# A change to a kernel

A Trainium2 kernel in raw Bass. Each change is traced through the code before it is run; then its result is given, and at the end why.

## The inputs

From the reference program:

~~~python
D_MODEL = 1024
BATCH = 1
SEQ = 512
DEPTH = 1
GRID_W = 64
HEAD_DIM = 64
ATTN_HEADS = 8
ATTN_KV_HEADS = 2
ATTN_GROUP = ATTN_HEADS // ATTN_KV_HEADS
ROPE_THETA = 10000.0
Q_BLOCK = 128
HGRN_HEADS = 8
HGRN_KEY_DIM = 64
HGRN_VAL_DIM = 64
HGRN_CHUNK = 32
ATTN_WIDTH = ATTN_HEADS * HEAD_DIM
KV_WIDTH = ATTN_KV_HEADS * HEAD_DIM
HGRN_KW = HGRN_HEADS * HGRN_KEY_DIM
HGRN_VW = HGRN_HEADS * HGRN_VAL_DIM
D_FF = 2816
NORM_EPS = 1e-6
IN_SPLITS = (ATTN_WIDTH, KV_WIDTH, KV_WIDTH, HGRN_KW, HGRN_KW, HGRN_KW, HGRN_VW, HGRN_VW, D_MODEL, D_MODEL)
IN_WIDTH = 3 * KV_WIDTH + ATTN_WIDTH - KV_WIDTH + 3 * HGRN_KW + 2 * HGRN_VW + 2 * D_MODEL
kernel_name = "hybrid_gqa_axial_hgrn2_macaron"
_drawn_inputs = setup_inputs
def setup_inputs(seed: int = 0) -> dict:
    key = jax.random.key(seed)
    ks = jax.random.split(key, 20)
    f32 = jnp.float32
    def w(k, shape, fan_in):
        return jax.random.normal(k, shape, f32) * (fan_in ** -0.5)
    def gain(k, shape):
        return 1.0 + 0.02 * jax.random.normal(k, shape, f32)
    return {
        "x": jax.random.normal(ks[0], (BATCH, SEQ, D_MODEL), f32),
        "ffn1_norm_g": gain(ks[1], (DEPTH, D_MODEL)),
        "ffn1_w_gate": w(ks[2], (DEPTH, D_MODEL, D_FF), D_MODEL),
        "ffn1_w_up": w(ks[3], (DEPTH, D_MODEL, D_FF), D_MODEL),
        "ffn1_w_down": w(ks[4], (DEPTH, D_FF, D_MODEL), D_FF),
        "mix_norm_g": gain(ks[5], (DEPTH, D_MODEL)),
        "w_in": w(ks[6], (DEPTH, D_MODEL, IN_WIDTH), D_MODEL),
        "q_norm_g": gain(ks[7], (DEPTH, HEAD_DIM)),
        "k_norm_g": gain(ks[8], (DEPTH, HEAD_DIM)),
        "hgrn_lb_logits": 0.1 * jax.random.normal(ks[9], (2, DEPTH + 1, HGRN_KW), f32),
        "hgrn_out_norm_g": gain(ks[10], (DEPTH, HGRN_VW)),
        "w_branch_attn": w(ks[11], (DEPTH, ATTN_WIDTH, D_MODEL), ATTN_WIDTH),
        "w_branch_hgrn": w(ks[12], (DEPTH, HGRN_VW, D_MODEL), HGRN_VW),
        "w_out": w(ks[13], (DEPTH, D_MODEL, D_MODEL), D_MODEL),
        "ffn2_norm_g": gain(ks[14], (DEPTH, D_MODEL)),
        "ffn2_w_gate": w(ks[15], (DEPTH, D_MODEL, D_FF), D_MODEL),
        "ffn2_w_up": w(ks[16], (DEPTH, D_MODEL, D_FF), D_MODEL),
        "ffn2_w_down": w(ks[17], (DEPTH, D_FF, D_MODEL), D_FF),
        "final_norm_g": gain(ks[18], (D_MODEL,)),
    }
def setup_inputs(seed=0):
    import zlib
    import numpy as np
    out = dict(_drawn_inputs(seed))
    spreads = {}
    factors = {'ffn1_norm_g': 5.869,
     'mix_norm_g': 5.759,
     'q_norm_g': 8.0,
     'k_norm_g': 8.0,
     'hgrn_lb_logits': 8.0,
     'hgrn_out_norm_g': 8.0,
     'ffn2_norm_g': 7.548,
     'final_norm_g': 2.91}
    for name, (base, spread) in spreads.items():
        noise = np.random.default_rng([zlib.crc32(name.encode()), seed]).standard_normal(out[name].shape)
        drawn = base * np.exp(spread * noise) if base else spread * noise
        out[name] = __import__('jax').numpy.asarray(drawn.astype(out[name].dtype))
    for name, factor in factors.items():
        out[name] = (out[name] * factor).astype(out[name].dtype)
    return out
~~~

## The kernel

This version passes the check below. Parts that the changes do not touch are left out, as marked.

~~~python
from contextlib import ExitStack
import numpy as np
import concourse.bass as bass
from concourse import mybir
F32 = mybir.dt.float32
F32R = mybir.dt.float32r
I32 = mybir.dt.int32
U32 = mybir.dt.uint32
ALU = mybir.AluOpType
ACT = mybir.ActivationFunctionType
AX = mybir.AxisListType
P = 128
D, S, FF = 1024, 512, 2816
HD = 64
NH, NKV = 8, 2
HH = 8
CHUNK = 32
SUPER = 2 * CHUNK
NSUP = S // SUPER
EPS = 1e-6
ROOT_D = D ** -0.5
KT = D // P
FT = FF // P
ST = S // P
# ... lines 25 to 27 left out
PAIRS = HH // 2
# ... lines 29 to 46 left out
TILES = 2 * PAIRS
SCRATCH = 2048
ITEMS = 4 * ST
MIX_CONSTS = [("cos", S), ("sin", S), ("keep", S), ("mask", 2 * P), ("head_mean", P)]
MIX_COLS = sum(w for _, w in MIX_CONSTS)
def build(nc, xT_in, up1, down1, proj, gates, branch, wout, up2, down2, mix_const, small_const, gains, gain_row, lb_logits, x_spill, out):
    with ExitStack() as ctx:
        def sb(name, shape, dt=F32):
            return ctx.enter_context(nc.sbuf_tensor(name, shape, dt))
        def sem(name):
            return ctx.enter_context(nc.semaphore(name))
# ... lines 58 to 67 left out
        tok_sum = sb("tok_sum", [P, ST, 2])
        tok_b, tok_v, tok_y, tok_t = (sb(n, [P, ST]) for n in ("tok_b", "tok_v", "tok_y", "tok_t"))
# ... lines 70 to 72 left out
        xT = sb("xT", [P, KT, S])
# ... lines 74 to 84 left out
        def at(name, kib, shape, dt=F32):
            n = 4 * int(np.prod(shape[1:]))
            assert kib * 1024 + n <= REGION, name
            return nc.alloc_sbuf_tensor_at(name, shape, dt, offset=region_at + int(kib * 1024))
        assert ffn_words * 4 <= 88 * 1024
        g_hi, g_lo = at("g_hi", 0, [P, FT, S], F32R), at("g_lo", 44, [P, FT, S], F32R)
        rs_t = at("rs_t", 94, [P, S])
        gn, sg, un = at("gn", 88, [P, S]), at("sg", 90, [P, S]), at("un", 92, [P, S])
        x_tok = at("x_tok", 94, [P, ST, D])
        out_gain = xT[:, 0:2, :].rearrange("p a b -> p (a b)")
        forget = at("forget", 0, [P, HH, S])
        yb = at("yb", 0, [P, 2 * PAIRS, S], F32R)
        ya_hi, ya_lo = at("ya_hi", 16, [P, 4, S], F32R), at("ya_lo", 24, [P, 4, S], F32R)
        hq, hgate = at("hq", 32, [P, 4, S]), at("hgate", 40, [P, 4, S])
        v_h = at("v_h", 48, [P, ST, S])
        consts = at("consts", 56, [P, MIX_COLS])
# ... lines 101 to 105 left out
        qk = at("qk", 64, [P, 5, S])
        v_a = at("v_a", 74, [P, ST, P])
        prob = at("prob", 76, [P, 2, S])
        prob_t = at("prob_t", 80, [P, 2, ST, P])
        q_cos = prob
        q_swap = [at("q_swap0", 16, [P, S]), at("q_swap1", 18, [P, S])]
        v_tmp = at("v_tmp", 85, [P, S])
# ... lines 113 to 119 stand in the diff
        v_exp = [at("v_exp0", 88, [P, ST, HD, 2]), at("v_exp1", 80, [P, ST, HD, 2])]
        kq_far = at("kq_far", 82, [P, NSUP, 2, CHUNK])
        state = [at("state0", 84, [P, HD, NSUP]), at("state1", 86, [P, HD, NSUP])]
        sc_m = [at("sc_m0", 96, [P, 2, S]), at("sc_m1", 100, [P, 2, S])]
        decay = [at("decay0", 104, [P, S])[:], at("decay1", 106, [P, S])[:]]
        spare = at("spare", 108, [P, 1, S])
        o_ms, o_rs = at("o_ms", 92, [P, S]), at("o_rs", 94, [P, S])
        o_t = at("o_t", 56, [P, S])
        o_u = at("o_u", 58, [P, S])
        m_hi, m_lo = at("m_hi", 66, [P, KT, S], F32R), at("m_lo", 48, [P, KT, S], F32R)
        places = {"x": xT, "hq": hq, "hgate": hgate, "spare": spare, "k_in0": k_in[0][:].unsqueeze(1),
                  "k_in1": k_in[1][:].unsqueeze(1)}
        gate_at = [places[name][:, n, :] for name, n in GATE_PLACES]
        ps = ctx.enter_context(nc.psum_tensor("ps", [P, 8, S], F32))
        UP_BANKS, RES_BANKS, MEAN_BANK, Y_BANKS = (0, 2), 4, 6, (6, 7)
        XT_BANKS, TOK_BANKS = (4, 5, 7), (4, 0)
        raw_loaded = [sem(f"raw_loaded{i}") for i in range(RAW_SLOTS)]
        x_loaded = [sem(f"x_loaded{n}") for n in range(KT)]
        const_loaded, small_loaded, mix_loaded = sem("const_loaded"), sem("small_loaded"), sem("mix_loaded")
        hi_done, lo_done, unit_done = sem("hi_done"), sem("lo_done"), sem("unit_done")
        x_done, sq_done, sum_done = sem("x_done"), sem("sq_done"), sem("sum_done")
        hh_done, h_done, mean_done = sem("hh_done"), sem("h_done"), sem("mean_done")
        rv_done, rln_done, ry_done, rs_done = sem("rv_done"), sem("rln_done"), sem("ry_done"), sem("rs_done")
        gate_read, up_read, sig_done = sem("gate_read"), sem("up_read"), sem("sig_done")
        prod_done, act_done, ghi_done, glo_done = sem("prod_done"), sem("act_done"), sem("ghi_done"), sem("glo_done")
        dve_seq, act_seq, pool_seq = sem("dve_seq"), sem("act_seq"), sem("pool_seq")
        lb_loaded, lb_exp, lb_ready = sem("lb_loaded"), sem("lb_exp"), sem("lb_ready")
        proj_read = sem("proj_read")
        vt_done, vn_done = sem("vt_done"), sem("vn_done")
        qsq_done, qms_done, qeps_done, qr_done = sem("qsq_done"), sem("qms_done"), sem("qeps_done"), sem("qr_done")
        cos_done = sem("cos_done")
        qn_done, rope_done = sem("qn_done"), sem("rope_done")
        qswap_done = [sem(f"qswap_done{i}") for i in range(2)]
        s_done, nm_done, p_done, pt_done = sem("s_done"), sem("nm_done"), sem("p_done"), sem("pt_done")
        pta_done, ptb_done, pv_done = sem("pta_done"), sem("ptb_done"), sem("pv_done")
        inv_done, pn_done, yahi_done, yalo_done = sem("inv_done"), sem("pn_done"), sem("yahi_done"), sem("yalo_done")
        fs_done, sl_done, sil_done = sem("fs_done"), sem("sl_done"), sem("sil_done")
        k_done, lf_done, b_done = sem("k_done"), sem("lf_done"), sem("b_done")
        d1_done, d3_done = sem("d1_done"), sem("d3_done")
        fd_done, fac_done, kfar_done, qfar_done = sem("fd_done"), sem("fac_done"), sem("kfar_done"), sem("qfar_done")
        e5_done = sem("e5_done")
        e1_done, e2_done, e3_done, e4_done = sem("e1_done"), sem("e2_done"), sem("e3_done"), sem("e4_done")
        qs_done, ks_done, ke_done, qe_done = sem("qs_done"), sem("ks_done"), sem("ke_done"), sem("qe_done")
# ... lines 163 to 168 stand in the diff
        br_read, m_done, mhi_done, mlo_done = sem("br_read"), sem("m_done"), sem("mhi_done"), sem("mlo_done")
        xt_done, xtok_done, grow_loaded = sem("xt_done"), sem("xtok_done"), sem("grow_loaded")
        tok_done, res_done, tsq_done, tgain_done = sem("tok_done"), sem("res_done"), sem("tsq_done"), sem("tgain_done")
        tv_done, tln_done, ty_done, trs_done = sem("tv_done"), sem("tln_done"), sem("ty_done"), sem("trs_done")
        out_dve, out_act, out_stored = sem("out_dve"), sem("out_act"), sem("out_stored")
        part_loaded = [[sem(f"part_loaded{i}{h}") for i in range(2)] for h in range(3)]
        first_hi, first_lo, warm_ready = sem("first_hi"), sem("first_lo"), sem("warm_ready")
# ... lines 176 to 181 stand in the diff
        def _(sp):
            def x_part(n):
                sp.dma_start(xT[:, n, :], xT_in[:, n, :]).then_inc(x_loaded[n], 16)
            def weight_part(i, h):
                part = slice(PART * h, PART * (h + 1))
# ... lines 187 to 203 left out
            for name, count, width in STREAMS:
                if name == "proj":
# ... lines 206 to 216 left out
                    continue
# ... lines 218 to 222 left out
            for t in range(ST):
                if t < ST - 1:
# ... lines 225 to 228 left out
            sp.wait_ge(out_stored, 16 * 2 * ST)
        @block.gpsimd
        def _(pool):
            nc.gpsimd.memset(g_lo[:, 0, :].bitcast(F32), 0.0).then_inc(warm_ready, 1)
            def accumulate(first, a):
                pool.wait_ge(sq_done, a + 1)
                if first:
# ... lines 236 to 244 left out
            for masked in sc_m:
# ... lines 246 to 252 left out
            supers = lambda t: t.rearrange("p (n c) -> p n c", c=SUPER)
            def key(u):
                pool.wait_ge(fs_done, u + 1)
                if u == 0:
                    pool.wait_ge(s_done, 2 * ITEMS)
                if u >= 2:
                    pool.wait_ge(ks_done, u - 1)
                nc.gpsimd.tensor_scalar(k_in[u % 2][:], forget[:, u, :], lb_minus_one[:, u:u + 1], one_minus_lb[:, u:u + 1],
                                        ALU.mult, ALU.add).then_inc(k_done, 1)
            def to_end(u):
                pool.wait_ge(b_done, u + 1)
                if u == 0:
# ... lines 265 to 271 stand in the diff
            def query(u):
                pool.wait_ge(e1_done, u + 1)
                pool.wait_ge(sil_done, u // 2 + 1)
                nc.gpsimd.tensor_tensor(q_sc[:], q_sc[:], hq[:, u // 2, :], ALU.mult).then_inc(qs_done, 1)
                pool.wait_ge(qs_done, u + 1)
                pool.wait_ge(fac_done, u + 1)
                late = 1 - u % 2
                nc.gpsimd.tensor_tensor(kq_far[:, :, late, :], supers(q_sc[:])[:, :, CHUNK * late:CHUNK * (late + 1)],
                                        fac[:, u % 2, :, late].unsqueeze(2).to_broadcast([P, NSUP, CHUNK]), ALU.mult).then_inc(qfar_done, 1)
# ... lines 281 to 283 left out
            def values(p):
                if p:
                    pool.wait_ge(con_done, 2 * p)
                else:
                    pool.wait_ge(vn_done, 5)
                    pool.wait_ge(sil_done, HH)
                    pool.wait_ge(pv_done, ITEMS)
                shape = [P, ST, HD, 2]
                for a in range(2):
                    h = 2 * p + a
# ... lines 294 to 301 stand in the diff
            values(0)
            to_end(1)
            for u in range(TILES - 1):
                query(u + 1)
                key_to_end(u + 1)
                if u + 2 < TILES:
                    key(u + 2)
                if u % 2:
                    values(u // 2 + 1)
                if u + 2 < TILES:
# ... lines 312 to 316 left out
            for t in range(ST):
# ... lines 318 to 320 left out
        def _(act):
# ... lines 322 to 325 left out
            act.dma_start(xT[:, 1, :], xT_in[:, 1, :]).then_inc(x_loaded[1], 16)
            act.dma_start(raw[:, 0, PART:2 * PART], up1[0, :, PART:2 * PART]).then_inc(part_loaded[1][0], 16)
            act.dma_start(xT[:, 3, :], xT_in[:, 3, :]).then_inc(x_loaded[3], 16)
            act.sem_inc(unit_done, W_CREDIT)
            act.sem_inc(hi_done, FIRST_UNITS)
            def split_hi(cst, it=0, width=None):
# ... lines 332 to 337 left out
                A(w_hi[:, cst % 4, 0:width], raw[:, cst % 2, 0:width], ACT.Copy).then_inc(hi_done, 1)
            def x_tile(r, it, q, split):
# ... lines 340 to 343 left out
                A(sq[:], xT[:, n, :], ACT.Square).then_inc(sq_done, 1)
                if split:
                    A(h_hi[:, n, :], xT[:, n, :], ACT.Copy,
                      scale=gain[:, bass.ds(8 * r + n, 1)]).then_inc(hh_done, 1)
            def x_to_tokens(groups):
                for g in groups:
                    act.wait_ge(xt_done, g + 1)
                    A(x_tok[:, g // 2, S * (g % 2):S * (g % 2 + 1)], ps[:, XT_BANKS[g % 3], :], ACT.Copy).then_inc(xtok_done, 1)
            def down_tokens():
# ... lines 353 to 356 left out
                for t in range(ST):
                    act.wait_ge(res_done, t + 1)
                    A(xT[:, 2 + t, :], x_tok[:, t, 0:S], ACT.Square, scale=ROOT_D, accum_out=tok_sum[:, t, 0:1]).then_inc(tsq_done, 1)
                    for u in range(FT // 2 + 3 * t, min(FT, FT // 2 + 3 * t + 3)):
                        split_hi(base + u + AHEAD)
                for t in range(ST):
                    act.wait_ge(res_done, ST + t + 1)
# ... lines 364 to 367 left out
                    act.wait_ge(tsq_done, ST + t + 1)
# ... lines 369 to 373 left out
                    A(x_tok[:, t, 0:S], x_tok[:, t, 0:S], ACT.Copy, scale=tok_y[:, t:t + 1]).then_inc(out_act, 1)
                act.wait_ge(out_act, ST)
                act.dma_start(out[ST - 1, :, 0:S], x_tok[:, ST - 1, 0:S]).then_inc(out_stored, 16)
            def rms_estimate(m):
                act.wait_ge(mean_done, m + 1)
                A(sq[:], ps[:, MEAN_BANK, :], ACT.Copy, scale=1.0 / D, bias=EPS).then_inc(rv_done, 1)
# ... lines 380 to 431 left out
            for n in range(KT):
                act.wait_ge(x_loaded[n], 16)
                A(h_hi[:, n, :], xT[:, n, :], ACT.Copy, scale=gain[:, n:n + 1]).then_inc(hh_done, 1)
                if n in PART_BEHIND:
                    first_parts(PART_BEHIND.index(n) + 1)
            for n in range(KT):
                if n >= 3:
                    act.wait_ge(sum_done, n - 1)
                A((sq, un)[n % 2][:] if n else sq_sum[:], xT[:, n, :], ACT.Square).then_inc(sq_done, 1)
# ... lines 441 to 443 left out
            def prob_t_copy(q):
                act.wait_ge(pt_done, 2 * q + 1)
                if q:
                    act.wait_ge(pv_done, q)
                A(prob_t[:, 0, :, :].rearrange("p a b -> p (a b)"), ps[:, 4, :], ACT.Copy).then_inc(pta_done, 1)
            def exp_scores(q):
                for a in range(2):
                    act.wait_ge(nm_done, 2 * q + 1 + a)
                    if q:
                        act.wait_ge(pt_done, 2 * q - 1 + a)
                    A(prob[:, a, :], ps[:, 2 + a, :], ACT.Exp, bias=neg_max[:, q, a:a + 1],
                      accum_out=prob_sum[:, q, a:a + 1]).then_inc(p_done, 1)
            def normalize_probs(q):
                act.wait_ge(inv_done, q + 1)
                for a in range(2):
                    A(prob[:, a, :], prob[:, a, :], ACT.Copy, scale=inv_sum[:, q, a:a + 1]).then_inc(pn_done, 1)
            def y_hi(t):
                act.wait_ge(pv_done, 4 * t + 4)
                A(ya_hi[:, t, :], ps[:, Y_BANKS[t % 2], :], ACT.Copy).then_inc(yahi_done, 1)
            def sigmoids():
                act.wait_ge(proj_read, len(PROJ) + BANK_CREDIT)
                for j in range(HH):
                    A(forget[:, j, :], forget[:, j, :], ACT.Sigmoid).then_inc(fs_done, 1)
                    if j >= 4:
                        act.wait_ge(sil_done, j - 3)
                    A(silu_tmp[j % 4][:], (hq, hgate)[j // 4][:, j % 4, :], ACT.Sigmoid).then_inc(sl_done, 1)
# ... lines 470 to 472 left out
            act.dma_start(x_spill, xT[:]).then_inc(spilled, 16)
            nc.scalar.preload_act_table_set("natural_log_exp_and_others")
            base = BASE["proj"]
            for i, (kind, t) in enumerate(PROJ):
# ... lines 477 to 479 left out
                if 3 <= i <= 7:
# ... lines 481 to 484 left out
                    A(q_ms[:], ps[:, 4, :], ACT.Copy, bias=EPS).then_inc(qeps_done, 1)
# ... lines 486 to 489 left out
                if 0 <= i - FIRST_ITEM - 1 < ITEMS:
# ... lines 491 to 495 left out
                if kind in ("ak", "aq"):
# ... lines 497 to 500 left out
                    A(q_sq[:], qk[:, m, :], ACT.Square).then_inc(qsq_done, 1)
                w = V_TILES.get(i - 1)
                if w is not None:
                    act.wait_ge(vt_done, w + 1)
                    vt = ps[:, 7, :].rearrange("p (a b) -> p a b", b=P)
                    A(v_a[:] if w == 0 else v_h[:, :, P * (w - 1):P * w], vt, ACT.Copy).then_inc(vn_done, 1)
# ... lines 507 to 511 left out
                if 0 <= q < ITEMS:
# ... lines 513 to 515 left out
                act.wait_ge(k_done, u + 1)
                A(forget[:, u, :], forget[:, u, :], ACT.Ln, bias=lb[:, u:u + 1], scale=one_minus_lb[:, u:u + 1]).then_inc(lf_done, 1)
            def exponentials(u):
                act.wait_ge(d1_done, u + 1)
                if u == 0:
                    act.wait_ge(pv_done, ITEMS)
# ... lines 522 to 528 stand in the diff
                act.wait_ge(fd_done, u + 1)
                A(fac[:, u % 2, :, :], fac[:, u % 2, :, :], ACT.Exp).then_inc(fac_done, 1)
                n = slice(first, first + NSUP - 1)
                ends = b[:].rearrange("p (n c) -> p n c", c=SUPER)[:, n, end]
                A(decay[u % 2].rearrange("p (e n) -> p e n", n=NSUP)[:, :, n],
                  ends.unsqueeze(1).to_broadcast([P, HD, NSUP - 1]), ACT.Exp).then_inc(e5_done, 1)
# ... lines 535 to 540 left out
            def norm_exp(t):
                act.wait_ge(oms_done, t + 1)
                A(o_ms[:], ps[:, 6, :], ACT.Copy, bias=EPS).then_inc(oeps_done, 1)
                act.wait_ge(oeps_done, t + 1)
                A(o_rs[:], o_ms[:], ACT.Ln).then_inc(act_seq, 1)
                act.wait_ge(act_seq, 5 + t + 1)
                A(o_rs[:], o_rs[:], ACT.Exp, scale=-0.5).then_inc(or_done, 1)
            def yb_hi(t):
                act.wait_ge(on_done, t + 1)
                A(yb[:, 2 * t, :], o_u[:], ACT.Copy).then_inc(ybhi_done, 1)
            def keys_to_sbuf(u):
                act.wait_ge(kt_done, u + 1)
                if u:
                    act.wait_ge(con_done, u)
                A(k_nat[:], ps[:, 6, :], ACT.Copy).then_inc(kn_done, 1)
            def outputs_to_sbuf(t):
# ... lines 557 to 564 stand in the diff
            split_hi(gate_base + g0 + AHEAD)
            split_hi(gate_base + g1 + AHEAD)
            exponentials(0)
            log_f(1)
            y_hi(3)
            for g in GATES_SILU:
# ... lines 571 to 573 left out
            for u in range(TILES):
                for g in GATES_TILE[u][:1]:
                    split_hi(gate_base + g + AHEAD)
                if u + 2 < TILES:
# ... lines 578 to 580 left out
                if u + 1 < TILES:
# ... lines 582 to 584 left out
                if u + 2 < TILES:
# ... lines 586 to 595 left out
            for n in range(KT):
# ... lines 597 to 602 left out
                A(m_hi[:, n, :], gate_at[2 * n], ACT.Copy).then_inc(mhi_done, 1)
                if n == 4:
                    act.wait_ge(mlo_done, 4)
                    act.wait_ge(spilled, 16)
                    act.dma_start(xT[:], x_spill).then_inc(x_back, 16)
# ... lines 608 to 618 left out
        def _(dve):
            V = nc.vector
            seq = [0]
            def link(ins):
                seq[0] += 1
                ins.then_inc(dve_seq, 1)
                dve.wait_ge(dve_seq, seq[0])
            def tt(out, a, b, op):
                return V.tensor_tensor(out, a, b, op)
# ... lines 628 to 652 left out
            def residual(r, it, q, done, factor):
                n = 2 * it + q
                dve.wait_ge(unit_done, done)
                stt(xT[:, n, :], ps[:, RES_BANKS + q % 2, :], factor, xT[:, n, :], ALU.mult, ALU.add).then_inc(x_done, 1)
# ... lines 657 to 732 left out
            def first_parts(h):
                part = slice(PART * h, PART * (h + 1))
                for i in range(FIRST_UNITS):
                    dve.wait_ge(first_hi, FIRST_UNITS * h + i + 1)
                    tt(w_lo[:, i, part], raw[:, i, part], w_hi[:, i, part].bitcast(F32), ALU.subtract).then_inc(first_lo, 1)
            def first_sum(n):
                dve.wait_ge(sq_done, n + 1)
                dve.wait_ge(sum_done, n)
                tt(sq_sum[:], sq_sum[:], (sq, un)[n % 2][:], ALU.add).then_inc(sum_done, 1)
# ... lines 742 to 753 left out
            def y_lo(t):
                dve.wait_ge(yahi_done, t + 1)
                tt(ya_lo[:, t, :], ps[:, Y_BANKS[t % 2], :], ya_hi[:, t, :].bitcast(F32), ALU.subtract).then_inc(yalo_done, 1)
# ... lines 757 to 759 left out
            def attention_step(q):
                if 0 <= q - 1 < ITEMS:
                    dve.wait_ge(pt_done, 2 * q)
# ... lines 763 to 767 left out
            def lower_bound():
# ... lines 769 to 771 left out
                tt(lbt[:, 1, :], lbl[:, 1, :], lb[:], ALU.subtract).then_inc(lb_ready, 1)
# ... lines 773 to 779 left out
            def silu(j):
                dve.wait_ge(sl_done, j + 1)
                dst = (hq, hgate)[j // 4][:, j % 4, :]
                tt(dst, dst, silu_tmp[j % 4][:], ALU.mult).then_inc(sil_done, 1)
            base = BASE["proj"]
            for i, (kind, t) in enumerate(PROJ):
# ... lines 786 to 794 left out
                if 0 <= i - FIRST_ITEM - 1 < ITEMS:
# ... lines 796 to 806 left out
                dst = {"av": v_tmp[:], "hi": v_tmp[:], "ak": qk[:, 0, :], "aq": qk[:, min(1 + t, 4), :], "hf": forget[:, t, :],
                       "hq": hq[:, t % 4, :], "hg": hgate[:, t % 4, :]}[kind]
                dve.wait_ge(unit_done, base + i + 1 + W_CREDIT)
                tt(dst, ps[:, i % 2, :], rs[:], ALU.mult).then_inc(proj_read, 1)
                if 4 <= i <= 8:
# ... lines 812 to 814 left out
                    link(tt(q_t[:], q_swap[m % 2][:], c["sin"], ALU.mult))
                    dve.wait_ge(cos_done, m + 1)
                    tt(qk[:, m, :], q_cos[:, m % 2, :], q_t[:], ALU.add).then_inc(rope_done, 1)
# ... lines 818 to 822 left out
            def gate_evac(g):
                if g == 0:
                    dve.wait_ge(spilled, 16)
                dve.wait_ge(unit_done, gate_base + g + 1 + W_CREDIT)
                tt(gate_at[g], ps[:, g % 2, :], rs[:], ALU.mult).then_inc(proj_read, 1)
# ... lines 828 to 837 stand in the diff
                mid = b3[:, :, CHUNK // 2 if u % 2 else CHUNK // 2 - 1]
                tt(chunks(k_sc[u % 2][:]), b3, mid.unsqueeze(2).to_broadcast([P, 2 * NSUP, CHUNK]), ALU.subtract).then_inc(d1_done, 1)
                b6 = supers(b[:])
                if u % 2:
                    tt(fac[:, 1, :, :], b6[:, :, 16:33:16], b6[:, :, 32:49:16], ALU.subtract).then_inc(fd_done, 1)
                else:
                    tt(fac[:, 0, :, :], b6[:, :, 31:48:16], b6[:, :, 15:32:16], ALU.subtract).then_inc(fd_done, 1)
            def normalize(t):
                dve.wait_ge(or_done, t + 1)
                link(newton(o_rs[:], o_ms[:], o_u[:]))
                link(stt(o_t[:], o_t[:], gain[:, 34 + t:35 + t], o_rs[:], ALU.mult, ALU.mult))
                tt(o_u[:], o_t[:], hgate[:, t, :], ALU.mult).then_inc(on_done, 1)
                dve.wait_ge(on_done, t + 1)
            def yb_lo(t):
                dve.wait_ge(ybhi_done, t + 1)
                tt(yb[:, 2 * t + 1, :], o_u[:], yb[:, 2 * t, :].bitcast(F32), ALU.subtract).then_inc(yblo_done, 1)
                dve.wait_ge(yblo_done, t + 1)
            def query_key(u):
                par = u % 2
                dve.wait_ge(e2_done, u + 1)
                tt(k_sc[par][:], k_sc[par][:], k_in[par][:], ALU.mult).then_inc(ks_done, 1)
                dve.wait_ge(ks_done, u + 1)
# ... lines 860 to 867 stand in the diff
                    dve.wait_ge(o_done, u - 1)
                d = u % 2
                V.copy_predicated(sc_m[d][:].rearrange("p a (j b) -> p (a j) b", b=P),
                                  c["mask"][:, P * d:P * (d + 1)].bitcast(U32).unsqueeze(1).to_broadcast([P, 2 * ST, P]),
                                  ps[:, 2:4, :].rearrange("p a (j b) -> p (a j) b", b=P)).then_inc(scm_done, 1)
            def scan_states(u):
                dve.wait_ge(con_done, u + 1)
                dve.wait_ge(e5_done, u + 1)
                if u >= 2:
                    dve.wait_ge(o_done, u - 1)
                turn = slice(None, None, -1 if u % 2 else 1)
                con, flat = ps[:, 4 + u % 2, :], state[u % 2][:].rearrange("p e n -> p (e n)")
                V.tensor_tensor_scan(flat[:, turn], decay[u % 2][:, turn], con[:, turn], 0.0, ALU.mult, ALU.add).then_inc(state_done, 1)
            g0, g1 = GATES_ATTN
            dve.wait_ge(s_done, 2 * ITEMS)
            gate_evac(g0)
            for j in range(HH):
                silu(j)
            cumulate(0)
            gate_lo(g0)
            gate_evac(g1)
            gate_lo(g1)
            g2, g3, g4 = GATES_SILU
# ... lines 891 to 896 stand in the diff
            gate_lo(g3)
            gate_lo(g4)
            gate_evac(g4)
            dve.wait_ge(zero_done, 4)
            for u in range(TILES):
                t, odd = u // 2, u % 2
                mask_scores(u)
                if u + 1 < TILES:
                    query_key(u + 1)
                if odd and t:
# ... lines 907 to 912 stand in the diff
                for g in GATES_TILE[u][1:]:
                    gate_lo(g)
                    gate_evac(g)
                if not odd and t:
                    normalize(t - 1)
# ... lines 918 to 925 left out
            for n in range(KT):
# ... lines 927 to 930 left out
                tt(ga, ps[:, bank, :], ga, ALU.mult)
                tt(gb, ps[:, bank + 1, :], gb, ALU.mult).then_inc(br_read, 1)
                dve.wait_ge(br_read, n + 1 + BANK_CREDIT)
                tt(ga, ga, gb, ALU.add).then_inc(m_done, 1)
                dve.wait_ge(mhi_done, n + 1)
                tt(m_lo[:, n, :], ga, m_hi[:, n, :].bitcast(F32), ALU.subtract).then_inc(mlo_done, 1)
# ... lines 937 to 947 left out
        def _(pe):
            T = nc.tensor
            def product(bank, slot, tiles, moving_hi, moving_lo, first_wait=None, start=True, stop=True, off=0):
                for j in range(tiles):
                    if first_wait:
                        first_wait(j)
                    cols = slice(P * (off + j), P * (off + j + 1))
                    T.matmul(ps[:, bank, :], w_hi[:, slot, cols], moving_hi(j), start=start and j == 0, stop=False)
                    T.matmul(ps[:, bank, :], w_hi[:, slot, cols], moving_lo(j), start=False, stop=False)
                    ins = T.matmul(ps[:, bank, :], w_lo[:, slot, cols], moving_hi(j), start=False,
# ... lines 958 to 963 left out
            def mean(m):
# ... lines 965 to 967 left out
                T.matmul(ps[:, MEAN_BANK, :], ones, sq_sum[:], start=True, stop=True).then_inc(mean_done, 1)
            def x_transposes(g):
# ... lines 970 to 972 left out
                for i in range(4):
                    ins = T.transpose(ps[:, XT_BANKS[g % 3], P * i:P * (i + 1)], xT[:, 4 * half + i, P * t:P * (t + 1)], ident)
                ins.then_inc(xt_done, 1)
            def token_products(t, half, slot, kp, last=False):
                rows = slice(P * t, P * (t + 1))
                for i in range(2):
                    j, bank = 2 * kp + i, TOK_BANKS[half] + t
                    cols = slice(S * i, S * (i + 1))
                    first, end = kp == 0 and i == 0, kp == FT // 2 - 1 and i == 1
                    T.matmul(ps[:, bank, :], g_hi[:, j, rows], w_hi[:, slot, cols], start=first, stop=False)
                    T.matmul(ps[:, bank, :], g_lo[:, j, rows], w_hi[:, slot, cols], start=False, stop=False)
                    ins = T.matmul(ps[:, bank, :], g_hi[:, j, rows], w_lo[:, slot, cols], start=False, stop=end)
                return ins
            def down_tokens():
                base, half_units = BASE["down2"], FT // 2
                pe.wait_ge(xtok_done, 2 * ST)
                for half in range(2):
# ... lines 990 to 992 left out
                    for kp in range(half_units - (2 if half else 0)):
# ... lines 994 to 997 left out
                        for t in range(ST):
                            ins = token_products(t, half, cst % 4, kp)
                        ins.then_inc(unit_done, 1)
# ... lines 1001 to 1005 left out
            def first_pair():
                banks = UP_BANKS
                for j in range(KT):
                    cols = slice(P * j, P * (j + 1))
# ... lines 1010 to 1018 left out
                    for i, bank in enumerate(banks):
                        if new:
                            pe.wait_ge(first_lo, FIRST_UNITS * h + i + 1)
                        ins = T.matmul(ps[:, bank, :], w_lo[:, i, cols], h_hi[:, j, :], start=False, stop=j == KT - 1)
# ... lines 1023 to 1067 left out
            def scores(q):
# ... lines 1069 to 1071 left out
                for a in range(2):
                    if q:
                        pe.wait_ge(p_done, 2 * q - 1 + a)
                    rows = slice(HD * a, HD * (a + 1))
                    T.matmul(ps[:, 2 + a, :], qk[rows, 1 + t, P * qt:P * (qt + 1)], qk[rows, 0, :],
                             start=True, stop=True).then_inc(s_done, 1)
            def prob_transposes(q):
                for a, ev in ((0, pta_done), (1, ptb_done)):
# ... lines 1080 to 1082 left out
                    for j in range(ST):
                        ins = T.transpose(ps[:, 4 + a, P * j:P * (j + 1)], prob[:, a, P * j:P * (j + 1)], ident)
                    ins.then_inc(pt_done, 1)
            def weighted(q):
# ... lines 1087 to 1095 left out
                for j in range(ST):
                    for a in range(2):
                        rows = slice(HD * a, HD * (a + 1))
                        ins = T.matmul(ps[rows, Y_BANKS[t % 2], P * qt:P * (qt + 1)], v_a[:, j, rows], prob_t[:, a, j, :],
                                       start=j == 0, stop=j == ST - 1)
                ins.then_inc(pv_done, 1)
            def items(q):
                if 0 <= q - 2 < ITEMS:
                    weighted(q - 2)
                if 0 <= q - 1 < ITEMS:
                    prob_transposes(q - 1)
                if 0 <= q < ITEMS:
                    scores(q)
            for i, (kind, t) in enumerate(PROJ):
# ... lines 1110 to 1118 left out
                if w is not None:
# ... lines 1120 to 1122 left out
                    for j in range(ST):
                        ins = T.transpose(ps[:, 7, P * j:P * (j + 1)], v_tmp[:, P * j:P * (j + 1)], ident)
                    ins.then_inc(vt_done, 1)
                if 2 <= i <= 6:
# ... lines 1127 to 1130 left out
                    T.matmul(ps[:, 4, :], c["head_mean"], q_sq[:], start=True, stop=True).then_inc(qms_done, 1)
# ... lines 1132 to 1143 left out
                cst = BASE["gates"] + g
                product(g % 2, cst % 4, KT // 2, lambda j: h_hi[:, KT // 2 + j, :], lambda j: h_lo[:, KT // 2 + j, :],
                        start=False, off=KT // 2).then_inc(unit_done, 1)
            for q, g in zip(range(len(PROJ) - FIRST_ITEM, ITEMS + 3), GATES_ATTN):
                gate_unit(g)
# ... lines 1149 to 1155 stand in the diff
                T.matmul(ps[:, 6, :], c["head_mean"], o_ms[:], start=True, stop=True).then_inc(oms_done, 1)
            def key_transposes(u):
                pe.wait_ge(ke_done, u + 1)
                if u >= 3 and u % 2:
                    pe.wait_ge(oeps_done, u // 2)
                if u:
                    pe.wait_ge(kn_done, u)
                for j in range(ST):
                    ins = T.transpose(ps[:, 6, P * j:P * (j + 1)], k_end[:, P * j:P * (j + 1)], ident)
                ins.then_inc(kt_done, 1)
            def chunk_scores(u):
# ... lines 1167 to 1170 left out
                for j in range(ST):
                    cols = slice(P * j, P * (j + 1))
                    for a, rows in enumerate(head_rows):
                        T.matmul(ps[:, 2 + a, cols], k_sc[u % 2][rows, cols], q_sc[rows, cols], start=True, stop=True)
# ... lines 1175 to 1177 left out
                for n in range(NSUP):
                    s0 = SUPER * (n % 2) + CHUNK * early
                    cols = slice(SUPER * n + CHUNK * late, SUPER * n + CHUNK * (late + 1))
                    for a, rows in enumerate(head_rows):
                        ins = T.matmul(ps[s0:s0 + CHUNK, 2 + a, cols], kq_far[rows, n, early, :], kq_far[rows, n, late, :],
                                       start=True, stop=True)
                ins.then_inc(sc_done, 1)
            def contributions(u):
# ... lines 1186 to 1189 left out
                for j in range(ST):
                    for a, rows in enumerate(head_rows):
                        ins = T.matmul(ps[rows, 4 + u % 2, :].rearrange("p (e n) -> p e n", n=NSUP)[:, :, 2 * j:2 * j + 2],
                                       k_nat[:, P * j + HD * a:P * j + HD * (a + 1)],
                                       v_exp[a][:, j, :, :], start=True, stop=True)
                ins.then_inc(con_done, 1)
# ... lines 1196 to 1216 stand in the diff
            for u in range(TILES):
                contributions(u)
                gate_first_half(GATES_TILE[u][0])
                if u and u % 2 == 0:
                    mean_square(u // 2 - 1)
                gate_second_half(GATES_TILE[u][0])
                if u + 1 < TILES:
# ... lines 1224 to 1244 left out
            def wout_body(it, first=False):
                for q in range(4):
# ... lines 1247 to 1249 left out
                    wait = (lambda j: pe.wait_ge(mlo_done, j + 1)) if first and q == 0 else None
# ... lines 1251 to 1254 left out
def kernel(**inputs):
# ... lines 1256 to 1273 left out
    at, start = {}, 0
    for name, width in (("aq", NH * HD), ("ak", P), ("av", P), ("hq", S), ("ff", S), ("fb", S), ("hi", S), ("hg", S),
                        ("ga", D), ("gb", D)):
        at[name] = start
        start += width
    head = np.arange(HD)
    def cols(kind, t):
# ... lines 1281 to 1308 left out
    same = p[:, None] // SUPER == p[None] // SUPER
# ... lines 1310 to 1312 left out
    xT = a["x"][0].reshape(S, KT, P).transpose(2, 1, 0)
# ... lines 1314 to 1326 left out
~~~

## The check

Each version is built for the chip and then run in the instruction-level simulator with its race detector on. The run must end, and the outputs must be finite and agree with the reference within bounds. A version can fail by a data race, a semaphore race, a deadlock, NaN or inf, wrong values, a read of memory that it has not written, or a refusal by the build. The simulator fills memory that was never written with NaN and refuses most reads of bytes that still belong to an earlier tile.

## Change 1, to the kernel above

~~~diff
--- before.py
+++ after.py
@@ -113,7 +113,8 @@
         q_sq, q_ms, q_rs, q_t = (at(n, 87 + 2 * i, [P, S]) for i, n in enumerate(("q_sq", "q_ms", "q_rs", "q_t")))
         silu_tmp = [q_sq, q_ms, q_rs, q_t]
         k_in = [at("k_in0", 64, [P, S]), sq_sum]
-        b_cum = [at("b_cum0", 66, [P, S]), at("b_cum1", 68, [P, S]), at("b_cum2", 78, [P, S])]
+        b_cum = [at("b_cum0", 66, [P, S]), at("b_cum1", 68, [P, S])]
+        q_pad = [at("q_pad0", 78, [P, 7, S])[:, 0:7:6, :], xT[:, 6:8, :]]
         k_sc = [at("k_sc0", 70, [P, S]), at("k_sc1", 72, [P, S])]
         q_sc, k_end = at("q_sc", 74, [P, S]), at("k_end", 76, [P, S])
         k_nat = sq
@@ -163,6 +164,7 @@
         sc_done, scm_done, kt_done, kn_done = sem("sc_done"), sem("scm_done"), sem("kt_done"), sem("kn_done")
         zero_done, vexp_done, con_done, state_done = sem("zero_done"), sem("vexp_done"), sem("con_done"), sem("state_done")
         o_done, osq_done, oms_done = sem("o_done"), sem("osq_done"), sem("oms_done")
+        ocp_done, pad_zeroed = sem("ocp_done"), sem("pad_zeroed")
         oeps_done, or_done, on_done, ybhi_done, yblo_done = (sem(n) for n in (
             "oeps_done", "or_done", "on_done", "ybhi_done", "yblo_done"))
         spilled, x_back, sgate_done = sem("spilled"), sem("x_back"), sem("sgate_done")
@@ -176,6 +178,7 @@
         FIRST_UNITS, PARTS, PART, WARM, WARM_BANK = 2, 4, UW // 4, 8, 7
         PART_BEHIND = [1, 3, 4]
         RAW_CREDIT, W_CREDIT, BANK_CREDIT = RAW_SLOTS, W_SLOTS, 2
+        head_rows = (slice(0, HD), slice(HD, P))
         block = ctx.enter_context(nc.Block())
         last = UNITS - 1
         @block.sync
@@ -265,7 +268,7 @@
                     pool.wait_ge(pt_done, 2 * ITEMS)
                 else:
                     pool.wait_ge(kt_done, u)
-                b3 = supers(b_cum[u % 3][:])
+                b3 = supers(b_cum[u % 2][:])
                 end = b3[:, :, 0 if u % 2 else SUPER - 1]
                 nc.gpsimd.tensor_tensor(supers(k_end[:]), end.unsqueeze(2).to_broadcast([P, NSUP, SUPER]), b3,
                                         ALU.subtract).then_inc(d3_done, 1)
@@ -294,8 +297,13 @@
                     nc.gpsimd.tensor_tensor(v_exp[a][:], v_h[:, :, HD * h:HD * (h + 1)].unsqueeze(3).to_broadcast(shape),
                                             gain[:, 38:40].unsqueeze(1).unsqueeze(1).to_broadcast(shape),
                                             ALU.mult).then_inc(vexp_done, 1)
+            pool.wait_ge(spilled, 16)
+            nc.gpsimd.memset(q_pad[1], 0.0).then_inc(pad_zeroed, 1)
             key(0)
             key(1)
+            pool.wait_ge(sil_done, HH)
+            pool.wait_ge(pt_done, 2 * ITEMS)
+            nc.gpsimd.memset(q_pad[0], 0.0).then_inc(pad_zeroed, 1)
             to_end(0)
             query(0)
             key_to_end(0)
@@ -522,7 +530,7 @@
                     act.wait_ge(zero_done, 4)
                 if u:
                     act.wait_ge(sc_done, u)
-                b, first, end = b_cum[u % 3], (1, 0)[u % 2], (SUPER - 1, 0)[u % 2]
+                b, first, end = b_cum[u % 2], (1, 0)[u % 2], (SUPER - 1, 0)[u % 2]
                 A(q_sc[:], k_sc[u % 2][:], ACT.Exp).then_inc(e1_done, 1)
                 if u >= 2:
                     act.wait_ge(state_done, u - 1)
@@ -557,8 +565,13 @@
                 act.wait_ge(o_done, 2 * t + 2)
                 if t:
                     act.wait_ge(on_done, t)
-                A(o_t[:], ps[:, 7, :], ACT.Copy)
-                A(o_ms[:], ps[:, 7, :], ACT.Square).then_inc(osq_done, 1)
+                for a, rows in enumerate(head_rows):
+                    out = o_t[rows, :].rearrange("p (j b c) -> p j b c", b=2, c=P)
+                    for b, from_rows in enumerate(head_rows):
+                        A(out[:, :, b, :], ps[from_rows, 7, 2 * P * a:2 * P * (a + 1)].rearrange("p (j c) -> p j c", c=P),
+                          ACT.Copy).then_inc(ocp_done, 1)
+                act.wait_ge(ocp_done, 4 * t + 4)
+                A(o_ms[:], o_t[:], ACT.Square).then_inc(osq_done, 1)
             g0, g1 = GATES_ATTN
             sigmoids()
             log_f(0)
@@ -828,10 +841,8 @@
             chunks = lambda t: t.rearrange("p (n c) -> p n c", c=CHUNK)
             supers = lambda t: t.rearrange("p (n c) -> p n c", c=SUPER)
             def cumulate(u):
-                b, turn = b_cum[u % 3], slice(None, None, -1 if u % 2 else 1)
+                b, turn = b_cum[u % 2], slice(None, None, -1 if u % 2 else 1)
                 dve.wait_ge(lf_done, u + 1)
-                if u >= 3:
-                    dve.wait_ge(o_done, u - 2)
                 V.tensor_tensor_scan(b[:, turn], c["keep"], forget[:, u, turn], 0.0, ALU.mult, ALU.add).then_inc(b_done, 1)
                 dve.wait_ge(b_done, u + 1)
                 b3 = chunks(b[:])
@@ -860,8 +871,14 @@
                 dve.wait_ge(fac_done, u + 1)
                 tt(kq_far[:, :, par, :], supers(k_sc[par][:])[:, :, CHUNK * par:CHUNK * (par + 1)],
                    fac[:, par, :, par].unsqueeze(2).to_broadcast([P, NSUP, CHUNK]), ALU.mult).then_inc(kfar_done, 1)
+            def query_from_edge(u):
                 dve.wait_ge(e4_done, u + 1)
-                tt(b_cum[u % 3][:], b_cum[u % 3][:], hq[:, u // 2, :], ALU.mult).then_inc(qe_done, 1)
+                if u == 0:
+                    dve.wait_ge(pad_zeroed, 2)
+                if u >= 2:
+                    dve.wait_ge(o_done, u - 1)
+                for a, rows in enumerate(head_rows):
+                    tt(q_pad[u % 2][rows, a, :], b_cum[u % 2][rows, :], hq[rows, u // 2, :], ALU.mult).then_inc(qe_done, 1)
             def mask_scores(u):
                 dve.wait_ge(sc_done, u + 1)
                 if u >= 2:
@@ -891,6 +908,7 @@
             gate_evac(g2)
             y_lo(3)
             query_key(0)
+            query_from_edge(0)
             gate_lo(g2)
             gate_evac(g3)
             cumulate(1)
@@ -907,6 +925,8 @@
                     yb_lo(t - 1)
                 scan_states(u)
                 gate_lo(GATES_TILE[u][0])
+                if u + 1 < TILES:
+                    query_from_edge(u + 1)
                 if u + 2 < TILES:
                     cumulate(u + 2)
                 gate_evac(GATES_TILE[u][0])
@@ -1149,7 +1169,6 @@
                 items(q)
             for g in GATES_SILU:
                 gate_unit(g)
-            head_rows = (slice(0, HD), slice(HD, P))
             def mean_square(t):
                 pe.wait_ge(osq_done, t + 1)
                 pe.wait_ge(kn_done, min(2 * t + 3, TILES))
@@ -1196,21 +1215,24 @@
             def outputs(u):
                 t, d = u // 2, u % 2
                 pe.wait_ge(scm_done, u + 1)
-                pe.wait_ge(qe_done, u + 1)
+                pe.wait_ge(qe_done, 2 * u + 2)
                 pe.wait_ge(state_done, u + 1)
                 if d == 0 and t:
-                    pe.wait_ge(osq_done, t)
-                for j in range(ST):
-                    cols = slice(P * j, P * (j + 1))
-                    for a, rows in enumerate(head_rows):
+                    pe.wait_ge(ocp_done, 4 * t)
+                for j0 in (0, 2):
+                    for a in range(2):
                         h = 2 * t + a
-                        T.matmul(ps[rows, 7, cols], v_h[:, j, HD * h:HD * (h + 1)], sc_m[d][:, a, cols], start=d == 0 and j == 0, stop=False)
-                    carried = [n for n in range(2 * j, 2 * j + 2) if n != (NSUP - 1 if d else 0)]
-                    for n in carried:
-                        cc = slice(SUPER * n, SUPER * (n + 1))
-                        for rows in head_rows:
-                            ins = T.matmul(ps[rows, 7, cc], state[d][rows, :, n + 1 if d else n - 1], b_cum[u % 3][rows, cc],
-                                           start=False, stop=d == 1 and n == NSUP - 2)
+                        for b, rows in enumerate(head_rows):
+                            T.matmul(ps[rows, 7, 2 * P * a + HD * j0:2 * P * a + HD * j0 + P], v_h[:, j0 + b, HD * h:HD * (h + 1)],
+                                     sc_m[d][:, a, P * (j0 + b):P * (j0 + b + 1)], start=d == 0 and j0 == 0 and a == 0, stop=False)
+                    for i in range(2):
+                        for b, rows in enumerate(head_rows):
+                            n = 2 * (j0 + b) + i
+                            if n == (NSUP - 1 if d else 0):
+                                continue
+                            out = ps[rows, 7, :].rearrange("p (a j c) -> p a j c", a=2, c=SUPER)[:, :, j0 + i, :]
+                            ins = T.matmul(out, state[d][:, :, n + 1 if d else n - 1], q_pad[d][:, :, SUPER * n:SUPER * (n + 1)],
+                                           start=False, stop=d == 1 and n >= NSUP - 3)
                 ins.then_inc(o_done, 1)
             key_transposes(0)
             chunk_scores(0)
~~~

### Trace

1. Hunks in order.
- Buffers: `b_cum` drops to two (66, 68 KiB). `q_pad[0]` is planes 0 and 6 of a tensor at 78 KiB, and `q_pad[1]` is `xT[:, 6:8, :]`.
- Semaphores `ocp_done`, `pad_zeroed`; `head_rows` moves up.
- Pool: `to_end` indexes `u % 2`; two memsets, with waits on `spilled`, `sil_done`, `pt_done`.
- ACT: `exponentials` indexes `u % 2`; `outputs_to_sbuf` makes four half-partition copies, then squares `o_t`.
- DVE: `cumulate` loses its `o_done` wait; the edge query becomes `query_from_edge`, two writes into `q_pad`, called before the loop and after `scan_states`.
- PE: `outputs` re-lays bank 7, waits `qe_done` 2u+2 and `ocp_done` 4t.

2. Bytes of `q_pad[0]`. A plane is 2 KiB, so the planes are 78–80 and 90–92. The first is `prob` plane 1 (76–80). The second overlaps `q_ms` (89–91) and `q_rs` (91–93), that is `silu_tmp[1]` and `[2]`. `v_exp0` is 4·64·2·4 = 2048 bytes, 88–90; `o_ms` starts at 92; `state1` ends at 88. No printed live tensor collides later. The memset waits `sil_done` HH (the last silu read) and `pt_done` 2*ITEMS (the last transposes of `prob`). Those waits close it against both old tenants.

3. Bytes of `q_pad[1]`: do gates use `xT` planes 6 and 7? `GATE_PLACES` is left out. There are 8+4+4+1+1+1 = 19 places for 16 gates, and `hgate[:, 3]` is read by the last `normalize`. Six gates in x would fit, leaving two planes, but the lines that choose them are unseen. At the other end, the reload `act.dma_start(xT[:], x_spill)` follows ACT's `o_done` 8 wait in `outputs_to_sbuf(3)`, so PE reads are over.

4. Is the memset of planes 6 and 7 ordered after earlier `xT` readers? `pool.wait_ge(spilled, 16)` orders it after the spill DMA, whose full 16 means all data landed. Pool also waits `sq_done` in `accumulate`. The readers that make `h_hi` and `h_lo` must be ordered through left-out lines (470–472 before the spill and 246–252 on Pool). The printed lines show no violation; this remains open.

5. Can the new Pool waits block? `key(0)` and `key(1)` need `fs_done` and `s_done`, and come before the `sil_done` wait. DVE's silus need `sl_done` from `sigmoids`, which waits on no `k_done`. `to_end(0)` already needed `b_done` 1, issued after the silus. No cycle. `pad_zeroed` reaches 2 from one queue; DVE waits 2 at u=0, covering both pads. That wait also implies all silus of `hq`.

6. `b_cum` reuse. `cumulate(2)` in tile 0 overwrites `b_cum[0]`. Its DVE reader `query_from_edge(0)` is earlier than `cumulate(1)`, whose own wait on `b_done` 2 covers it, and waited `e4_done` 1, so the ACT reads before that exponential are over as well. Pool's d3 read must precede the in-place exponential; the ACT lines between are left out, but that dependency existed already and is not loosened here. PE no longer reads `b_cum`, so the lost `o_done` wait guarded nothing else there. `k_sc` is rewritten by `cumulate(u+2)`; `mask_scores(u)` waited `sc_done` u+1, covering `chunk_scores(u)`. Last trip: `cumulate(7)` at u=5 follows `query_from_edge(5)` and `(6)`. Sound.

7. `q_pad` reuse. `query_from_edge(u)` waits `o_done` u-1, so outputs(u-2) is complete: u=2 needs 1, u=7 needs 6. Only rows of head a in plane a are written, so the zeros persist. Progress: in tile u the call needs `o_done` u, for u up to 5 the value the removed `cumulate(u+2)` wait demanded in that tile. outputs(u-1) needs `scm_done` u, `qe_done` 2u and `state_done` u, all issued by DVE in tile u-1 or before. For u-1 = 2t, PE also needs `ocp_done` 4t from the previous pair's ACT copies, weaker than the old `osq_done` t. No hang.

8. The layout in bank 7. Values for token block j0+b of head a go to rows b, columns 256a+64·j0 .. +128. Carried n = 2(j0+b)+i goes to rows b, columns 256a+64(j0+i)+c. For j0=2, b=1, i=0, a=1: values cover 384..511 and carried n=6 covers 384..447, tokens 384..447. They match. The contraction is now 128 partitions; the zero half of `q_pad` removes the other head, and both operands span partitions 0–127.

9. Accumulation flags. `start` holds for d=0, j0=0, a=0 and each b. The Trainium skill's PSUM page says `first_mm` clears the bank's bits on the quadrants written. Rows 0–63 and 64–127 are thus cleared separately, and the a=1 and j0=2 products find clear bits and overwrite. d=1 only adds. Should a later start wipe a partial sum? Neither start follows any other product on its rows. Stop at d=1: rows 0 end at n=5, rows 64 at n=6, n=7 skipped; `n >= NSUP - 3` picks exactly 5 and 6. At d=0, n=0 is skipped and state index n-1 is at least 0; at d=1, n+1 is at most 7. `ins` is n=7 or n=5, the last issued; TensorE completes in order.

10. The copies out. Source rows b, columns 256a+128j+c go to `o_t` rows a, offset 256j+128b+c, token 128(2j+b)+c. Values used 64·j0 = 128j with j0 = 2j, so it matches. Partition starts are 0 and 64 with 64 partitions; the Trainium skill does not say that ScalarE input and output must share a start. The Square waits `ocp_done` 4t+4 before reading `o_t`, closing the same-engine read-after-write. `on_done` t guards `o_t` and `o_ms` against `normalize(t-1)`.

11. Is PE's release of bank 7 at `ocp_done` 4t early? The Square now reads SBUF, so the four copies are the only bank readers in that function. For t=1 the value 4 is all copies of t=0. First use at u=0 follows `y_lo(3)`, before `query_from_edge(0)` on DVE; `qe_done` 2 carries that order.

12. DVE operands: `q_pad`, `b_cum`, `hq` share start partition 0 or 64, so both SBUF inputs start in one quadrant. The fp32 memset on Pool touches SBUF only.

13. No fault follows from printed lines. The riskiest new access is the early memset of `xT` planes 6–7, ordered by `pool.wait_ge(spilled, 16)`, with the gate placement and other earlier readers unseen. If it fails, a data race there is likeliest; the forecast is a pass.

Verdict before the run: it passes the check (chance of passing: 77 in 100).

### Result

The version passed the check. It also gave the right result on a Trainium2 chip.

## Why change 1 passed

A near version failed with a data race:

~~~text
RaceCondition: Serialization hazard (Pool instruction with Q7 core 4 writing SBUF partitions 64-79 then Pool instruction with Q7 core 0 writing SBUF partitions 64-79): the earlier instruction is Pool instruction #23 and engine Pool is only synchronized with Pool instructions through #21 when the current instruction issues; two Q7 cores both reading, or both writing, the same 16 SBUF partitions at the same time can corrupt data and hang the Pool engine (seen on trn2 hardware). Make the Pool engine wait for the earlier instruction's completion before it issues the current one.
Earlier instruction:
[cut]
~~~

From that version to this one:

~~~diff
--- before.py
+++ after.py
@@ -298,16 +298,15 @@
                                             gain[:, 38:40].unsqueeze(1).unsqueeze(1).to_broadcast(shape),
                                             ALU.mult).then_inc(vexp_done, 1)
-            def zero_pads(d):
-                for a, rows in enumerate(head_rows):
-                    nc.gpsimd.memset(q_pad[d][rows, 1 - a, :], 0.0).then_inc(pad_zeroed, 1)
             pool.wait_ge(spilled, 16)
-            zero_pads(1)
+            nc.gpsimd.memset(q_pad[1], 0.0).then_inc(pad_zeroed, 1)
             key(0)
             key(1)
+            pool.wait_ge(sil_done, HH)
+            pool.wait_ge(pt_done, 2 * ITEMS)
+            nc.gpsimd.memset(q_pad[0], 0.0).then_inc(pad_zeroed, 1)
             to_end(0)
             query(0)
             key_to_end(0)
             values(0)
-            zero_pads(0)
             to_end(1)
             for u in range(TILES - 1):
@@ -875,4 +874,6 @@
             def query_from_edge(u):
                 dve.wait_ge(e4_done, u + 1)
+                if u == 0:
+                    dve.wait_ge(pad_zeroed, 2)
                 if u >= 2:
                     dve.wait_ge(o_done, u - 1)
@@ -1217,6 +1218,4 @@
                 pe.wait_ge(qe_done, 2 * u + 2)
                 pe.wait_ge(state_done, u + 1)
-                if u < 2:
-                    pe.wait_ge(pad_zeroed, 4)
                 if d == 0 and t:
                     pe.wait_ge(ocp_done, 4 * t)
~~~

Every printed Pool compute operand in the changed stretch starts at partition 0 and spans 128 partitions. `nc.gpsimd.memset(q_pad[1], 0.0)` and `nc.gpsimd.memset(q_pad[0], 0.0)` keep that. Each Q7 core therefore meets only its own 16 partitions, from one Pool instruction to the next.

The near version's `memset(q_pad[d][rows, 1 - a, :], 0.0)` with `rows` of `slice(HD, P)` started at partition 64. Cores count from the operand's start, so core 0 served 64-79. Core 4 serves those partitions in an operand that starts at 0. The message names exactly this pair. The current instruction is likely a memset of the upper half. The earlier one, #23, must reach partition 64 from start 0, so it is not the lower-half memset; which full-width instruction it is, and which `zero_pads` call, the message as cut does not tell. Pool was synchronized only through #21. The rule comes from the message.

Zeroing whole planes also covers bytes that DVE fills in `query_from_edge`. `dve.wait_ge(pad_zeroed, 2)` at `u == 0` puts both memsets first; no run that zeroes whole planes without that wait is shown. The earlier memset of `q_pad[0]` is kept off its old tenants by `pool.wait_ge(sil_done, HH)` and `pool.wait_ge(pt_done, 2 * ITEMS)`.

The trace in hindsight. Steps 2, 6, 7, 8 and 9 carried the forecast: bytes, pad reuse, the bank 7 layout and its flags all recount. Step 5 closes the order of memset and DVE write through `pad_zeroed`.

What is missing is the Pool core map: step 12 says of the memset only "touches SBUF only", and does not test its start partition against the neighbouring Pool instructions. Step 13 placed the main risk at the early memset of `xT` planes, not at the partition range.

Steps 3 and 4 rested on left-out lines (`GATE_PLACES`, earlier `xT` readers), and step 6 in part on left-out exponentials. The pass found no race there. The chip run gave the right result with the shifted ScalarE copies of step 10.

To carry over. When a change adds a Pool instruction on part of the partitions, count its Q7 cores from its start partition and check whether a neighbouring Pool instruction with another start puts a different core on the same 16 partitions without a wait. If it is widened to full height instead, check that the other engine's writes to the newly covered bytes wait for it.
